# A change to a kernel

A Trainium2 kernel in Tile. Each change is traced through the code before it is run; then its result is given, and at the end why.

## The reference

~~~python
import numpy as np
def setup_inputs():
    n = 10_000_000
    num_segments = 10000
    return {
        "data": np.random.randn(n).astype(np.float32),
        "segment_ids": np.sort(np.random.randint(0, num_segments, n)),
    }
def reference(data: np.ndarray, segment_ids: np.ndarray) -> np.ndarray:
    num_segments = int(segment_ids.max()) + 1
    sums = np.zeros(num_segments, dtype=np.float32)
    counts = np.zeros(num_segments, dtype=np.float32)
    np.add.at(sums, segment_ids, data)
    np.add.at(counts, segment_ids, 1)
    return sums / np.maximum(counts, 1)
import numpy as _np_drawn
_drawn = setup_inputs
def setup_inputs():
    _np_drawn.random.seed(111897659)
    return _drawn()
~~~

## The kernel

This version passes the check below. Parts that the changes do not touch are left out, as marked.

~~~python
from collections import defaultdict
from contextlib import ExitStack
import concourse.bass as bass
import concourse.tile as tile
from concourse import bass_utils, mybir
from concourse.masks import make_identity
from concourse._compat import with_exitstack
FP32 = mybir.dt.float32
BF16 = mybir.dt.bfloat16
I32 = mybir.dt.int32
I64 = mybir.dt.int64
ALU = mybir.AluOpType
ACT = mybir.ActivationFunctionType
AX = mybir.AxisListType
P = 128
D = 78125
L = 875
S = 175
K = L // S
NR = 90
LAST = D - (NR - 1) * L
TAIL = LAST - S
W = S
WO = 232
HO = WO // 2
E = 20
NX = NR + E
FAR = float(1 << 18)
EVENS = list(range(0, 45, 2))
ODDS = list(range(1, 45, 2))
NE, NOD = len(EVENS), len(ODDS)
LEAD = 5
ORDER = EVENS[:LEAD]
for _i in range(NOD):
    ORDER.append(ODDS[_i])
    ORDER += EVENS[LEAD + _i : LEAD + _i + 1]
SEQ = [2 * t + k for t in ORDER for k in (0, 1)]
AT = {r: s for s, r in enumerate(SEQ)}
GROUPS = [(0, 1), (1, 3), (3, 6), (6, 9), (9, 12), (12, 15), (15, 18), (18, 21), (21, 23)]
X_PIECE = 26
Y_PIECE = 0
X_DATA = 32
PLAN = [
    (-7, 99, -21, -39, -32, -20, 3, 8, -11),
    (-9, 2, 0, 0, 1, 3, 2, 9, 9),
    (0, 99, 3, 4, 4, 3, 2, 11, 16),
    (1, 2, 9, 4, 6, 18, 3, 27, 27),
    (9, 99, 10, 23, 22, 29, 99, 36, 41),
    (20, 1, 28, 30, 35, 41, 2, 50, 53),
    (35, 3, 38, 48, 46, 44, 2, 61, 65),
    (46, 99, 47, 53, 58, 56, 1, 72, 76),
    (51, 99, 66, 68, 70, 70, 99, 77, 81),
]
POS = {
    "extend": (39, 2),
    "ext_rows": (34, -2),
    "keys": (40, 99),
    "keysx": (24, 3),
    "taxes": (36, 2),
    "counts0": (24, 2),
    "sums0": (58, 1),
    "head": (54, 2),
    "keys1": (43, 2),
    "counts1": (23, 3),
    "sums1": (62, 2),
    "place": (25, 2),
    "keys2": (45, -2),
    "check": (50, 99),
    "pick": (72, -2),
    "last": (53, 1),
    "counts2": (76, 3),
    "hits": (88, 2),
    "sums2": (76, 2),
    "spread2": (56, 1),
# ... lines 75 to 81 stand in the diff
    "late": (77, 99),
    "place0": (58, 1),
    "recheck": (70, 1),
    "spans": (74, -2),
    "total": (61, 1),
    "diags": (22, 99),
    "copied": (60, 2),
    "bounds": (62, 2),
# ... lines 90 to 103 stand in the diff
ND = 2 * SHIFT + 1
NT1 = 91
M1 = 7
R1 = 8 * M1 - 2
R2 = NR + 4
RM = 74
LATE = list(range(RM, NR, 4))[5 - LEAD :]
RE = 84
C1, CA, C2 = 31, 67, 48
class Later(Exception):
    pass
def general_path(tc, pool, ppool, data, segment_ids, out2d, ramp):
    nc = tc.nc
    CH, U = 125, 5
    HI, LO = 79, 128
    data_p = data.rearrange("(p d) -> p d", p=P)
    ids_p = segment_ids.rearrange("(p d) -> p d", p=P)
    acc = pool.tile([HI, 2 * LO], FP32, name="g_acc")
    nc.vector.memset(acc, 0.0)
    with tc.For_i(0, D, CH) as c:
        i64 = pool.tile([P, CH], I64, name="g_i64")
        dat = pool.tile([P, CH], FP32, name="g_dat")
        part = pool.tile([P, CH], I32, name="g_part")
        hi = pool.tile([P, CH], FP32, name="g_hi")
        lo = pool.tile([P, CH], FP32, name="g_lo")
        nc.sync.dma_start(out=i64, in_=ids_p[:, bass.ds(c, CH)])
        nc.sync.dma_start(out=dat, in_=data_p[:, bass.ds(c, CH)])
        low = i64.bitcast(I32)[:, 0 : 2 * CH : 2]
        nc.vector.tensor_scalar(
            out=part, in0=low, scalar1=7, scalar2=None, op0=ALU.arith_shift_right
        )
        nc.vector.tensor_copy(out=hi, in_=part)
        nc.vector.tensor_scalar(
            out=part, in0=low, scalar1=LO - 1, scalar2=None, op0=ALU.bitwise_and
        )
        nc.vector.tensor_copy(out=lo, in_=part)
        with tc.For_i(0, CH, U) as j:
            prod = ppool.tile([HI, 2 * LO], FP32, name="g_prod")
            for u in range(U):
                oh = pool.tile([P, HI], FP32, name="g_oh")
                ol = pool.tile([P, 2 * LO], FP32, name="g_ol")
                at = bass.ds(j + u, 1)
                nc.vector.tensor_scalar(
                    out=oh, in0=ramp[:, 0:HI], scalar1=hi[:, at], scalar2=None, op0=ALU.is_equal
                )
                nc.vector.tensor_scalar(
                    out=ol[:, 0:LO], in0=ramp[:, 0:LO], scalar1=lo[:, at], scalar2=None, op0=ALU.is_equal
                )
                nc.vector.tensor_scalar(
                    out=ol[:, LO : 2 * LO], in0=ol[:, 0:LO], scalar1=dat[:, at], scalar2=None, op0=ALU.mult
                )
                nc.tensor.matmul(out=prod, lhsT=oh, rhs=ol, start=u == 0, stop=u == U - 1)
            nc.vector.tensor_add(out=acc, in0=acc, in1=prod)
    cnt = pool.tile([HI, LO], FP32, name="g_cnt")
    nc.vector.tensor_scalar(out=cnt, in0=acc[:, 0:LO], scalar1=1.0, scalar2=None, op0=ALU.max)
    nc.vector.reciprocal(out=cnt, in_=cnt)
    nc.vector.tensor_mul(out=cnt, in0=cnt, in1=acc[:, LO : 2 * LO])
# ... lines 161 to 164 left out
def own_outputs(t, o):
    def at(off, ap):
        return bass.AP(o.tensor, o.offset + off, ap)
    return [
# ... lines 169 to 171 left out
        (t[7:120:8, 78:NO], at(SHIFT + 624, [[625, 15], [1, 1]])),
# ... lines 173 to 180 left out
):
# ... lines 182 to 189 left out
    cpool = ctx.enter_context(tc.tile_pool(name="cpool", bufs=1))
    dpool = ctx.enter_context(tc.tile_pool(name="dpool", bufs=16))
    gpool = ctx.enter_context(tc.tile_pool(name="gpool", bufs=1))
    fpool = ctx.enter_context(tc.tile_pool(name="fpool", bufs=1))
    ppool = ctx.enter_context(tc.tile_pool(name="ppool", bufs=1, space=bass.MemoryType.PSUM))
# ... lines 195 to 222 left out
    def view(ap, dims):
        return bass.AP(ap.tensor, ap.offset, [list(ap.ap[0])] + dims)
    nc.scalar.activation(
        out=gt32[:, :, 0 : 2 * WO : 2], in_=view(q5[:, 0, 0:1], [[0, RING], [0, WO]]), func=ACT.Copy
# ... lines 227 to 229 left out
    nc.gpsimd.iota(wb_i[:, 0 : NR - 1], pattern=[[L, NR - 1]], base=-S, channel_multiplier=D)
    nc.gpsimd.iota(wb_i[:, NR - 1 : NR], pattern=[[0, 1]], base=(NR - 1) * L - TAIL, channel_multiplier=D)
# ... lines 232 to 234 left out
    nc.gpsimd.iota(i_i, pattern=[[1, L]], base=S, channel_multiplier=0)
# ... lines 236 to 238 left out
    nc.gpsimd.iota(rp_i[:, 0:NR], pattern=[[L, NR]], base=-S, channel_multiplier=0)
    nc.gpsimd.iota(rp_i[:, NR:NX], pattern=[[L, E]], base=D - S, channel_multiplier=0)
# ... lines 241 to 243 left out
    nc.gpsimd.iota(ur_i, pattern=[[7, NX]], base=0, channel_multiplier=0)
# ... lines 245 to 247 left out
    nc.gpsimd.iota(pc_i, pattern=[[0, 1]], base=0, channel_multiplier=1)
# ... lines 249 to 254 left out
    nc.vector.tensor_scalar(
        out=plast, in0=pc, scalar1=float(P - 1), scalar2=1.0e6, op0=ALU.is_equal, op1=ALU.mult
# ... lines 257 to 259 left out
    nc.gpsimd.iota(sp_i, pattern=[[0, 1]], base=8 * SHIFT, channel_multiplier=625)
# ... lines 261 to 271 left out
    nc.gpsimd.iota(jj_i, pattern=[[1, P]], base=0, channel_multiplier=0)
# ... lines 273 to 284 left out
    FFP = cpool.tile([P, NX + 1], FP32, name="FFP")
    FF = FFP[:, 1:]
# ... lines 287 to 301 left out
    def own(t, i, j):
        return view(t[:, 4 * i : 4 * i + 1], [[4, j - i], [1, 2]])
    def odd(t, i, j):
        return view(t[:, 4 * i + 2 : 4 * i + 3], [[4, j - i], [1, 2]])
    def each(t, r, n):
        return view(t[:, r : r + 1], [[4, n]])
    def pair(t):
        return view(t[:, 0:1], [[2, NOD], [1, 2]])
    slots, queue, made = {}, [], set()
    def mark(what, rows):
        made.update((what, r) for r in rows)
    def need(what, rows):
        if not all((what, r) in made for r in rows):
            raise Later(what, [r for r in rows if (what, r) not in made])
# ... lines 316 to 334 left out
    def limits(a, b):
# ... lines 336 to 338 left out
        def s2():
            nc.vector.tensor_scalar(
                out=NB[:, a:b], in0=BT[:, a:b], scalar1=1.0, scalar2=None, op0=ALU.not_equal
            )
            mark('NB', range(a, b))
        return [s1, s2]
    def first_look(i, j):
        last = j == NE
# ... lines 347 to 352 left out
        def s1():
            v.tensor_reduce(
                out=e(SG), in_=view(pr32[:, 4 * i, 0:1], [[8 * K, j - i], [2 * K, 2], [2, K]]), axis=AX.X, op=ALU.add
            )
        def s2():
            v.scalar_tensor_tensor(
                out=e(ST), in0=view(pr32[:, 4 * i + 1, 0:1], [[8 * K, j - i], [2 * K, 2]]), scalar=float(K),
                in1=e(SG), op0=ALU.mult, op1=ALU.subtract,
            )
        def s3():
            need('NB', rows_of(i, j, 0))
            v.scalar_tensor_tensor(
                out=e(ST), in0=e(NB), scalar=FAR, in1=e(ST), op0=ALU.mult, op1=ALU.add
            )
        def s4():
            room(2 * (j - i))
            v.scalar_tensor_tensor(
                out=e(IDX), in0=e(ST), scalar=float(S), in1=e(wb), op0=ALU.mult, op1=ALU.add
            )
            if last:
                c = slice(NR - 1, NR)
                v.scalar_tensor_tensor(
                    out=IDX[:, c], in0=ST[:, c], scalar=float(TAIL), in1=wb[:, c], op0=ALU.mult, op1=ALU.add
                )
            for r in rows_of(i, j, 0):
                gather(r, W)
        def s5():
            v.scalar_tensor_tensor(
                out=e(YY), in0=e(ST), scalar=float(K + 1), in1=e(SG), op0=ALU.mult, op1=ALU.add
            )
            if last:
                v.tensor_scalar(
                    out=tl, in0=ST[:, NR - 1 : NR], scalar1=-1.0, scalar2=float(TAIL - S),
                    op0=ALU.add, op1=ALU.mult,
                )
        return [s0, s1, l2, s2, s3, s4, s5]
    def add_ids(r):
# ... lines 390 to 392 left out
        w = W if r % 4 < 2 else WO
        nc.scalar.activation(
            out=junk_a[:, 0:w], in_=gt32[:, slots[r], 0 : 2 * w : 2], func=ACT.Copy,
            accum_out=GS[:, r : r + 1],
        )
    def second_look(i, j):
        def s1():
            e = lambda t: own(t, i, j)
            need('GS', rows_of(i, j, 0))
            mark('KK', rows_of(i, j, 0))
            nc.vector.scalar_tensor_tensor(
                out=e(KK), in0=e(YY), scalar=float(S // K), in1=e(GS), op0=ALU.mult, op1=ALU.subtract
            )
            if j == NE:
                nc.vector.tensor_add(out=KK[:, NR - 1 : NR], in0=KK[:, NR - 1 : NR], in1=tl)
        return [s1]
    def prepare(i, j):
        def s1():
# ... lines 411 to 415 left out
            e.tensor_scalar(
                out=own(LN, i, j), in0=own(NB, i, j), scalar1=-1024.0 * FAR, scalar2=-3.0 * L,
                op0=ALU.mult, op1=ALU.add,
            )
            e.tensor_scalar(
                out=o(FB), in0=o(NB), scalar1=128.0 * FAR, scalar2=float(L - HO), op0=ALU.mult, op1=ALU.add
# ... lines 422 to 424 left out
            e.tensor_scalar(
                out=o(WV), in0=view(pr32[:, 4 * i + 2, 0:1], [[8 * K, n], [2 * K, 2]]),
                scalar1=float(WO), scalar2=float(WO), op0=ALU.mult, op1=ALU.add,
# ... lines 428 to 430 left out
    def bridge(i, j):
# ... lines 432 to 442 left out
        def s2():
            v.scalar_tensor_tensor(
                out=LL[:, i:j], in0=each(LK, 4 * i + 1, n), scalar=float(L), in1=each(LK, 4 * i, n),
                op0=ALU.add, op1=ALU.max,
            )
# ... lines 448 to 451 left out
        def s4():
            v.scalar_tensor_tensor(
                out=DD[:, i:j], in0=SM[:, i:j], scalar=-4.0, in1=DD[:, i:j], op0=ALU.add, op1=ALU.mult
            )
        def s5():
            v.scalar_tensor_tensor(
                out=each(CC, 4 * i + 2, n), in0=DD[:, i:j], scalar=-1.0 / 6.0, in1=LL[:, i:j],
                op0=ALU.mult, op1=ALU.add,
            )
            v.scalar_tensor_tensor(
                out=each(CC, 4 * i + 3, n), in0=DD[:, i:j], scalar=1.0 / 6.0, in1=RR[:, i:j],
                op0=ALU.mult, op1=ALU.add,
# ... lines 464 to 475 left out
        return [s1, s2, s3, s4, s5, s6, s7, s8]
    def bridged(i, j):
        def s1():
            need('GS', rows_of(i, j, 2))
            mark('KK', rows_of(i, j, 2))
            nc.vector.tensor_sub(out=odd(KK, i, j), in0=odd(ZV, i, j), in1=odd(GS, i, j))
        return [s1]
    def hits():
        def s1():
# ... lines 485 to 487 left out
            e.tensor_scalar(
                out=pair(uu), in0=view(pr32[:, 2, 0:1], [[8 * K, NOD], [2 * K, 2]]), scalar1=float(WO),
                scalar2=float(HO), op0=ALU.mult, op1=ALU.add,
            )
            e.tensor_tensor(out=pair(uu), in0=pair(uu), in1=o(GS), op=ALU.subtract)
            e.tensor_tensor(out=uu, in0=uu, in1=uu, op=ALU.mult)
            e.tensor_scalar(out=uu, in0=uu, scalar1=(HO - 0.5) ** 2, scalar2=None, op0=ALU.is_gt)
            mark('bad', [0])
            e.tensor_tensor(out=pair(bad[:, 2 * NX + 8 :]), in0=pair(uu), in1=o(BT), op=ALU.mult)
        return [s1]
    def total(t):
        n = min(2 * L, D - 2 * t * L)
        mark('T', [2 * t, 2 * t + 1])
        nc.scalar.activation(
            out=junk_a[:, 0:n], in_=tiles[t][:, 0:n], func=ACT.Copy, accum_out=T[:, 2 * t : 2 * t + 1]
        )
    def split(r):
        need('KK', [r])
        mark('A', [r])
        n = min(L, D - r * L)
        d = tiles[r // 2][:, (r % 2) * L : (r % 2) * L + n]
        nc.vector.scalar_tensor_tensor(
            out=junk_v[:, 0:n], in0=iota[:, 0:n], scalar=KK[:, r : r + 1], in1=d,
            op0=ALU.is_ge if r % 2 else ALU.is_lt, op1=ALU.mult,
            accum_out=(B if r % 2 else A)[:, r : r + 1],
        )
    def middles(a, b, w=2):
        n = len(range(a, b, w))
        def odd(t):
            return view(t[:, a + 1 : a + 2], [[w, n]])
        def even(t):
            return view(t[:, a : a + 1], [[w, n]])
        def s1():
            need('A', [*range(a, b, w), *range(a + 1, b, w)])
            need('T', range(a, b, w))
            nc.vector.tensor_sub(out=odd(A), in0=even(T), in1=even(A))
        def s2():
            nc.vector.tensor_sub(out=odd(A), in0=odd(A), in1=odd(B))
            mark('M', [*range(a, b, w), *range(a + 1, b, w)])
        return [s1, s2]
    base1 = cpool.tile([P, 1], FP32, name="base1")
    delta = cpool.tile([P, 1], FP32, name="delta")
    dm = cpool.tile([P, ND], FP32, name="dm")
    KEY = cpool.tile([P, NX + PAD], FP32, name="KEY")
    RB = cpool.tile([P, R2], FP32, name="RB")
    RX = cpool.tile([P, E], FP32, name="RX")
    PS = cpool.tile([P, R2 + 1], FP32, name="PS")
    PX = cpool.tile([P, E + 1], FP32, name="PX")
    MX = cpool.tile([P, E], FP32, name="MX")
    XX = cpool.tile([P, NX], FP32, name="XX")
    RF = cpool.tile([P, NX + PAD], FP32, name="RF")
    sel = cpool.tile([P, NT1 // 7, 7, 8], FP32, name="sel")
    tab = cpool.tile([P, NT1], FP32, name="tab")
    tax = cpool.tile([P, NT1], FP32, name="tax")
    DG = cpool.tile([P, ND, P], FP32, name="DG")
    acc = ppool.tile([P, NO], FP32, name="acc")
    KL = cpool.tile([P, R2 - R1], FP32, name="KL")
    pa = cpool.tile([P, CA - C1, RM - R1], FP32, name="pa")
    xa = cpool.tile([P, CA - C1, RM - R1], FP32, name="xa")
    pb = cpool.tile([P, NO - C2, R2 - RM], FP32, name="pb")
# ... lines 548 to 554 stand in the diff
    OUT = cpool.tile([P, NO], FP32, name="OUT")
    nc.vector.memset(RF, 0.0)
    bad = cpool.tile([P, 2 * NX + 8 + 2 * NOD], FP32, name="bad")
    for t in (tab, tax, add, nbw, bad):
        shape = [[0, n] for _, n in list(t.ap)[1:]]
        nc.scalar.activation(out=t, in_=view(q5[:, 0, 0:1], shape), func=ACT.Copy)
    nc.vector.memset(PS[:, 0:1], 0.0)
    nc.vector.memset(PX[:, 0:1], 0.0)
    nc.gpsimd.memset(KEY, -1000.0)
    j1 = cpool.tile([P, NX], FP32, name="j1")
    j2 = cpool.tile([P, NX], FP32, name="j2")
    jb = cpool.tile([P, 4], FP32, name="jb")
    vx = cpool.tile([P, 1], FP32, name="vx")
    bads = cpool.tile([P, 1], FP32, name="bads")
    badi = cpool.tile([P, 1], I32, name="badi")
    ext = ppool.tile([P, 5 * E + 1], FP32, name="ext")
    badp = ppool.tile([P, 1], FP32, name="badp")
    def windows(ap, m0, m1):
        return view(ap[:, 8 * m0 : 8 * m0 + 1], [[8, m1 - m0], [1, 7], [1, 8]])
    def positions(a, b):
        need('NB', range(a, b))
        mark('Q', range(a, b))
        nc.vector.scalar_tensor_tensor(
            out=QQ[:, a:b], in0=NB[:, a:b], scalar=-512.0 * FAR, in1=rp[:, a:b], op0=ALU.mult, op1=ALU.add
        )
    def extend():
        def s1():
            for f in middles(0, E):
                f()
            nc.vector.tensor_copy(out=V[:, 0 : E + 1], in_=VI[:, 0 : E + 1])
        def s2():
            need('KK', range(E))
            need('NB', range(E))
            need('M', range(E))
            mark('KK', range(NR, NX))
            sh = ident[:, 1 : P + 1]
            nc.tensor.matmul(
                out=ext[:, 0 : 5 * E], lhsT=sh, rhs=q5[:, :, PAD : PAD + E], start=True, stop=True
            )
            nc.tensor.matmul(
                out=ext[:, 5 * E : 5 * E + 1], lhsT=sh, rhs=V[:, E : E + 1], start=True, stop=True
            )
        def s3():
            mark('V', [0])
            nc.vector.tensor_copy(
                out=q5[:, :, PAD + NR : PAD + NX],
# ... lines 601 to 610 left out
        return [s1, s2, s3, s4, s5]
    def keys(a, b):
# ... lines 613 to 617 left out
        def s2():
            need('V', [] if b <= NR else [0])
            need('VI', range(a, b) if b <= NR else [])
            need('base1', [0])
            v = VI[:, a:b] if b <= NR else V[:, a:b]
            nc.vector.tensor_scalar(
                out=KEY[:, PAD + a : PAD + b], in0=v, scalar1=base1[:, 0:1], scalar2=None, op0=ALU.subtract
            )
            mark('KEY', range(a, b))
            if a == 0:
                nc.vector.tensor_sub(out=delta, in0=sp, in1=base1)
# ... lines 629 to 637 left out
        return [s1, s2, s3, s4]
    def checked(c):
        e = nc.vector
        e.scalar_tensor_tensor(
            out=bad[:, c], in0=j2[:, c], scalar=21.75 * 21.75, in1=BT[:, c], op0=ALU.is_gt, op1=ALU.mult
        )
    def tracks(c):
        nc.vector.scalar_tensor_tensor(
            out=j1[:, c], in0=KEY[:, PAD + c.start : PAD + c.stop], scalar=-8.0, in1=ur[:, c],
            op0=ALU.mult, op1=ALU.add,
        )
    def check():
        v = nc.vector
        c = 2 * NX
        def s1():
            need('KEY', [*range(RC), *range(NR, NX)])
            need('NB', [*range(RC), *range(NR, NX)])
# ... lines 655 to 659 left out
        def s2():
            v.tensor_mul(out=j2, in0=j1, in1=j1)
            v.tensor_sub(out=jb[:, 1:2], in0=V[:, R2 : R2 + 1], in1=V[:, NR : NR + 1])
        def s3():
            checked(slice(0, RC))
# ... lines 665 to 667 left out
        def s4():
            checked(slice(NR, NX))
            v.scalar_tensor_tensor(
                out=bad[:, c : c + 1], in0=pc, scalar=0.0, in1=jb[:, 0:1], op0=ALU.is_equal, op1=ALU.mult
# ... lines 672 to 687 left out
        return [s1, s2, s3, s4, s5, s6]
    def recheck():
        v = nc.vector
        c = 2 * NX
        x = slice(RC, RE)
        def s1():
            need('KEY', range(RC, RE))
# ... lines 695 to 697 left out
        def s2():
            v.tensor_mul(out=j2[:, x], in0=j1[:, x], in1=j1[:, x])
        def s3():
            v.scalar_tensor_tensor(
                out=bad[:, NX:c], in0=BT[:, 0:NX], scalar=-1.0, in1=BT[:, 0:NX], op0=ALU.add, op1=ALU.mult
            )
        def s5():
            mark('bad', [4])
            checked(x)
        return [s1, s2, s3, s5]
    def bounds():
        v = nc.vector
        c = 2 * NX
        def s1():
            need('VI', [RM])
            v.scalar_tensor_tensor(
                out=bad[:, c + 6 : c + 7], in0=sp, scalar=float(C2), in1=VI[:, RM : RM + 1],
                op0=ALU.add, op1=ALU.is_gt,
            )
        def s2():
            need('VI', [RM - 1])
            v.scalar_tensor_tensor(
                out=bad[:, c + 7 : c + 8], in0=sp, scalar=float(CA), in1=VI[:, RM - 1 : RM],
                op0=ALU.add, op1=ALU.is_le,
            )
            mark('bad', [5])
        return [s1, s2]
    def sentinel():
        m = NR * K + 1 - NPR
        nc.scalar.activation(
            out=pr_flat.bitcast(I32)[:, 2 * NPR : 2 * (NPR + m)].rearrange("p (a b) -> p a b", b=2),
            in_=view(snt32[:, 0:1], [[0, m], [1, 2]]), func=ACT.Copy,
        )
    def first_outputs():
        need('tab', [0])
        nc.sync.dma_start(out=out2d[0:SHIFT, :].rearrange("n u -> u n"), in_=tab[0:1, 0:SHIFT])
    def values():
        need('bad', [2])
        verdict_reg.append(nc.values_load(badi[0:1, 0:1], min_val=0, max_val=1))
    def verdict():
        def s1():
            need('bad', [0, 1, 4, 5])
            nc.scalar.activation(out=junk_a[:, 0 : 2 * NX + 8 + 2 * NOD], in_=bad, func=ACT.Copy, accum_out=bads)
            mark('bad', [3])
            nc.tensor.matmul(out=badp, lhsT=ones, rhs=bads, start=True, stop=True)
        def s2():
            need('bad', [3])
            mark('bad', [2])
            nc.vector.tensor_scalar(out=badi, in0=badp, scalar1=0.0, scalar2=None, op0=ALU.not_equal)
# ... lines 747 to 764 stand in the diff
        def s4():
            nc.vector.reciprocal(out=ct, in_=ct)
        def s5():
            c = min(b, NR)
            need('RF', [NR] if c < b else [])
            mark('RB', range(a, b))
            nc.vector.tensor_mul(out=RB[:, a:c], in0=BT[:, a:c], in1=ct[:, 0 : c - a])
            if c < b:
                nc.vector.tensor_mul(out=RB[:, c:b], in0=MX[:, 0 : b - c], in1=ct[:, c - a : n])
        return [s1, s2, s3, s4, s5]
    def sums(a, b, weigh=True):
        m1, m2 = middles(a, min(b, NR))
        def s2():
# ... lines 778 to 788 stand in the diff
            mark('RF', range(a, b))
            nc.vector.tensor_mul(out=RF[:, PAD + a : PAD + b], in0=FF[:, a:b], in1=RB[:, a:b])
        return [m1, m2, s2, s3, s4] if weigh else [m1, m2, s2, s3]
    def ext_rows():
        ps = fpool.tile([P, E], FP32, name="psx")
        bp = fpool.tile([P, E], FP32, name="bpx")
        ct = fpool.tile([P, E], FP32, name="ctx")
        x = slice(NR, NX)
        v = nc.vector
        def s1():
            need('V', [0])
            need('NB', range(NR, NX))
            v.tensor_add(out=ps, in0=rp[:, x], in1=KK[:, x])
            v.tensor_add(out=XX[:, x], in0=A[:, x], in1=q5[:, 4, PAD + NR - 1 : PAD + NX - 1])
        def s2():
            v.tensor_mul(out=bp, in0=ps, in1=BT[:, x])
            v.tensor_tensor_scan(
                out=FF[:, x], data0=NBP[:, x], data1=XX[:, x], initial=FFP[:, 0:1], op0=ALU.mult, op1=ALU.add
            )
        def s3():
            v.tensor_tensor_scan(
                out=PX[:, 1 : E + 1], data0=bp, data1=bp, initial=PX[:, 0:1], op0=ALU.max, op1=ALU.max
            )
        def s4():
            v.tensor_sub(out=ct, in0=ps, in1=PX[:, 0:E])
        def s5():
            v.tensor_scalar(out=ct, in0=ct, scalar1=1.0, scalar2=None, op0=ALU.max)
            v.scalar_tensor_tensor(
                out=MX, in0=PX[:, 0:E], scalar=0.0, in1=BT[:, x], op0=ALU.is_gt, op1=ALU.mult
            )
        def s6():
            v.reciprocal(out=ct, in_=ct)
        def s7():
            v.tensor_mul(out=RX, in0=ct, in1=MX)
        def s8():
            mark('RF', range(NR, NX))
            v.tensor_mul(out=RF[:, PAD + NR : PAD + NX], in0=FF[:, x], in1=RX)
            v.scalar_tensor_tensor(
                out=MX, in0=PX[:, 0:E], scalar=0.0, in1=BT[:, x], op0=ALU.is_equal, op1=ALU.mult
            )
        return [s1, s2, s3, s4, s5, s6, s7, s8]
    def select(m0, m1):
        def s1():
            if m1 * 8 > R1 + 2:
                need('KEY', range(NR, NX))
            else:
                need('KEY', range(max(8 * m0 - PAD, 0), 8 * m1 + 8 - 2 - PAD - 2))
            mark('SEL', range(m0, m1))
            nc.vector.tensor_tensor(
                out=sel[:, m0:m1], in0=windows(KEY, m0, m1),
                in1=view(jj[:, 7 * m0 : 7 * m0 + 1], [[7, m1 - m0], [1, 7], [0, 8]]), op=ALU.is_equal,
            )
        return [s1]
    def table(m0, m1, t):
        def s1():
# ... lines 844 to 848 left out
            nc.vector.tensor_tensor(
                out=sel[:, m0:m1], in0=sel[:, m0:m1], in1=windows(RF, m0, m1), op=ALU.mult
            )
        def s2():
            mark('tab' if t is tab else 'tax', range(m0, m1))
            nc.vector.tensor_reduce(
                out=t[:, 7 * m0 : 7 * m1].rearrange("p (m k) -> p m k", k=7), in_=sel[:, m0:m1],
                axis=AX.X, op=ALU.add,
            )
        return [s1, s2]
    T1, CE = 7 * M1, 7 * M1 - ND + 1
    def diags():
        def one(d):
            def f():
                need('dm', [0])
                mark('DG', [d])
                nc.scalar.activation(out=DG[:, d, :], in_=ident[:, 0:P], func=ACT.Copy, scale=dm[:, d : d + 1])
            return f
        return [one(d) for d in range(ND)]
    def place(c0, c1, t):
        def one(d):
            def f():
# ... lines 871 to 873 left out
                need('acc', [] if first else [0])
                mark('acc', [0])
                a, b = (0, NO) if first else (c0, c1)
                nc.tensor.matmul(
                    out=acc[:, a:b], lhsT=DG[:, d, :], rhs=t[:, a + d : b + d], start=first, stop=False
                )
                mark('place', [(t is tab, d)])
            return f
        return [one(d) for d in range(ND)]
    def pick(e, o, c0, n, a, b):
        w = b - a
        def s1():
            c = min(b, NR)
            need('VI', range(a, c))
            need('V', [0] if c < b else [])
            e.tensor_scalar(
                out=KL[:, a - R1 : c - R1], in0=VI[:, a:c], scalar1=sp[:, 0:1], scalar2=None, op0=ALU.subtract
            )
            if c < b:
                e.tensor_scalar(
                    out=KL[:, c - R1 : b - R1], in0=V[:, c:b], scalar1=sp[:, 0:1], scalar2=None,
                    op0=ALU.subtract,
                )
        def s2():
            mark('pick', range(a, b))
            k, j = view(KL[:, a - R1 : a - R1 + 1], [[0, n], [1, w]]), view(jj[:, c0 : c0 + 1], [[1, n], [0, w]])
            if e is nc.vector:
                e.tensor_tensor(out=o, in0=k, in1=j, op=ALU.is_equal)
            else:
                e.tensor_tensor(out=o, in0=k, in1=j, op=ALU.subtract)
                e.tensor_scalar(out=o, in0=o, scalar1=0.0, scalar2=None, op0=ALU.is_equal)
        return [s1, s2]
    def spread(a, b):
        def s1():
            need('FF', range(a, b))
            need('RB', range(a, b))
            nc.vector.tensor_mul(out=RG[:, a:b], in0=FF[:, a:b], in1=RB[:, a:b])
            mark('RG', [0])
        def part(k):
            def f():
                need('RG', [0])
                need('pick', range(a, b))
                need('place', [(i, d) for i in (False, True) for d in range(ND)])
                r = a + k
                nc.scalar.activation(
                    out=xa[:, :, k], in_=pa[:, :, k], func=ACT.Copy, scale=RG[:, r : r + 1]
                )
                nc.tensor.matmul(
                    out=acc[:, C1:CA], lhsT=ident[:, 0:P], rhs=xa[:, :, k], start=False, stop=r == b - 1
                )
                if r == b - 1:
                    mark('acc', [1])
            return f
        return [s1], [part(k) for k in range(b - a)]
    def copied():
# ... lines 929 to 935 stand in the diff
    def back(t):
        return view(t[:, NC - 1, NW - 1 : NW], [[-1, NC * NW]])
    def spans():
        def s1():
            need('NB', range(RM, R2))
# ... lines 941 to 946 stand in the diff
            e = nc.gpsimd
            need('pick', range(RM, R2))
# ... lines 949 to 955 stand in the diff
            )
        def s3():
            e = nc.gpsimd
            n = len(LATE)
            at = lambda k: view(gg[:, 0, LATE[0] - RM + k : LATE[0] - RM + k + 1], [[NW, NC], [4, n]])
            e.tensor_tensor(out=ga, in0=at(0), in1=at(1), op=ALU.subtract)
            e.tensor_tensor(out=gb, in0=at(2), in1=at(1), op=ALU.subtract)
            mark('G', [0])
        return [s1, s2, s3]
    def base():
        m = middles(RM + 2, NR, 4) + (middles(RM, LATE[0], 4) if LATE[0] > RM else [])
        x = slice(RM, R2)
        def s3():
            need('M', [*range(RM + 2, NR, 4), *range(RM, LATE[0], 4)])
            need('M', [RM - 1])
            assert not any((k, r) in made for k in 'AM' for r in LATE)
            nc.vector.tensor_add(out=XX[:, x], in0=A[:, x], in1=q5[:, 4, PAD + RM - 1 : PAD + R2 - 1])
        def s4():
            need('FF', [RM - 1])
            nc.vector.scalar_tensor_tensor(
                out=XX[:, RM : RM + 1], in0=NB[:, RM - 1 : RM], scalar=FF[:, RM - 1 : RM], in1=XX[:, RM : RM + 1],
                op0=ALU.mult, op1=ALU.add,
            )
# ... lines 979 to 986 stand in the diff
            nc.vector.tensor_reduce(out=most, in_=add, axis=AX.X, op=ALU.add)
# ... lines 988 to 994 stand in the diff
                if t == 1:
                    nc.scalar.activation(out=add[:, :, o + t], in_=weight, func=ACT.Copy, scale=k)
                else:
                    nc.gpsimd.tensor_scalar(
                        out=add[:, :, o + t], in0=weight, scalar1=k, scalar2=None, op0=ALU.mult
                    )
                mark('late', [(i, t)])
            return f
        return [
            product(A[:, r : r + 1], ga[:, :, i], 0), product(T[:, r : r + 1], gg[:, :, r + 1 - RM], 1),
            product(B[:, r + 1 : r + 2], gb[:, :, i], 2),
        ]
    def end(k, weight, to):
        def f():
            need('base', [0])
            nc.vector.scalar_tensor_tensor(out=to, in0=weight, scalar=k, in1=most, op0=ALU.mult, op1=ALU.add)
        return f
    def ends():
        i = len(LATE) - 1
        r = LATE[i]
        return [
            end(A[:, r : r + 1], ga[:, :, i], most), end(T[:, r : r + 1], gg[:, :, r + 1 - RM], most),
            end(B[:, r + 1 : r + 2], gb[:, :, i], OUT[:, C2:NO]),
        ]
    def finish():
        for i, (src, dst) in enumerate(own_outputs(OUT, out2d[0:1, :])):
            (nc.scalar if i % 2 else nc.sync).dma_start(out=dst, in_=src)
        with tc.If(verdict_reg[0] > 0):
            general_path(tc, fpool, ppool, data, segment_ids, out2d, jj)
    NT = NE + NOD
    nc.vector.memset(snt32[:, 0:1], NSEG)
    nc.vector.memset(snt32[:, 1:2], 0)
    after = defaultdict(list)
    chains = []
    def put(r, every, steps):
        chains.append(r)
        for i, f in enumerate(steps):
            after[r + (i // every if every > 0 else -every * i)].append((len(chains), f))
    def run(todo):
        held, rest = set(), []
        for c, f in todo:
            if c in held:
                rest.append((c, f))
                continue
            try:
                f()
            except Later:
                held.add(c)
                rest.append((c, f))
        return rest
    def mixed(p, q):
        out = []
        for i in range(max(len(p), len(q))):
            out += p[i : i + 1] + q[i : i + 1]
        return out
    verdict_reg = []
    assert 8 * (H1 - 1) + 12 <= Q1
    sums_at = defaultdict(list)
    def plan(rows, lo, hi):
        n = hi - lo + 1
        for k, r in enumerate(rows):
            sums_at[lo + k * n // len(rows)].append(r)
    for g, (i, j) in enumerate(GROUPS):
        if g < HEAD:
            put(-1, 99, first_look(i, j))
    head = len(after[-1])
    put(-1, 99, second_look(*GROUPS[0]))
    for g, (i, j) in enumerate(GROUPS):
        look, pace, early, adds, second, cross, pace2, crossed, close = PLAN[g]
        o0, o1 = max(i - 1, 0), j - 1
        if g >= HEAD:
# ... lines 1066 to 1079 stand in the diff
    put(*POS["keys"], keys(0, 48))
    put(*POS["keysx"], keys(NR, NX)[1:2] + select(M1, NT1 // 7))
    put(*POS["diags"], diags())
    put(*POS["taxes"], table(M1, NT1 // 7, tax))
    put(*POS["place0"], place(CE, NO, tax))
    put(*POS["counts0"], counts(0, Q1))
    put(*POS["sums0"], sums(0, Q1) + select(0, H1) + table(0, H1, tab))
    put(*POS["head"], [first_outputs])
    put(*POS["keys1"], keys(48, 72)[1:])
    put(*POS["counts1"], counts(Q1, R1))
    put(*POS["sums1"], mixed(sums(Q1, R1), select(H1, M1)) + table(H1, M1, tab))
    put(*POS["place"], place(0, T1, tab))
    put(*POS["keys2"], mixed(keys(72, RE)[1:], pick(nc.vector, pa, C1, CA - C1, R1, RM)))
    put(*POS["check"], check())
    put(*POS["pick"], pick(nc.gpsimd, pb, C2, NO - C2, RM, R2))
    put(*POS["recheck"], recheck())
    put(*POS["bounds"], bounds())
    put(*POS["spans"], spans())
    put(*POS["last"], [lambda: positions(RE, NR)])
    put(*POS["counts2"], counts(R1, RM))
    put(*POS["hits"], hits())
    put(*POS["sums2"], sums(R1, RM, False))
    p, q = spread(R1, RM)
    put(*POS["spread2"], p)
    put(*POS["spread3"], q)
    put(*POS["copied"], copied())
    put(*POS["drain"], [drained])
# ... lines 1107 to 1116 stand in the diff
        put(s, 99, [p, q])
        put(max(s, AT[r] + 2), 99, [u])
# ... lines 1119 to 1124 stand in the diff
    pieces += [(load_mids, (i, min(i + 6, NOD)), at(i + 1) - 0.1) for i in range(4, NOD, 6)]
    pieces += [(load_mids, (0, 4), 0.4)]
    pieces.sort(key=lambda p: p[2])
    totals_at = defaultdict(list)
    for s in range(0, NR, 2):
        totals_at[s if s < TS else max(TS, s - TL)].append(SEQ[s] // 2)
    late_sums, late_steps = [], []
    pnext = 0
    nt = 0
    for s in range(-60, NR):
        while pnext < len(pieces) and pieces[pnext][2] <= s + X_DATA:
            f, a, _ = pieces[pnext]
            f(*a)
            pnext += 1
        while nt < NT and 2 * nt <= s + X_DATA:
            load_data(ORDER[nt])
            nt += 1
        if s == -X_DATA:
            nc.scalar.dma_start(
                out=snt[0 : P - 1, :],
                in_=segment_ids[D : N].rearrange("(p d) -> p d", d=D)[:, 0:1],
            )
        if s == -1:
            late_steps = run(after[s][:head])
        if s >= -1:
            late_sums = run(late_sums + [(0, lambda r=r: add_ids(r)) for r in sums_at[s]])
        if s == -1:
            late_steps = run(late_steps + after[s][head:])
        if s >= 0:
            for t in totals_at[s]:
                total(t)
            split(SEQ[s])
            late_steps = run(late_steps + after[s])
    assert not late_sums and not late_steps
    finish()
_INS = ['data', 'segment_ids']
_OUTS = [((10000,), 'float32')]
def kernel(**inputs):
    import numpy as _np
    import concourse.bacc as _bacc
    import concourse.tile as _tile
    from concourse import mybir as _mybir
    from concourse.bass_utils import run_bass_kernel_spmd as _run
    nc = _bacc.Bacc("TRN2", target_bir_lowering=False, num_devices=1)
    arrays, args = {}, []
    for name in _INS:
        a = _np.ascontiguousarray(inputs[name])
# ... lines 1172 to 1183 left out
~~~

## The check

Each version is built for the chip and then run in the instruction-level simulator with its race detector on. The run must end, and the outputs must be finite and agree with the reference within bounds. A version can fail by a data race, a semaphore race, a deadlock, NaN or inf, wrong values, a read of memory that it has not written, or a refusal by the build. The simulator fills memory that was never written with NaN and refuses most reads of bytes that still belong to an earlier tile. Tile gives a tile its slot at its first write; tiles of one tag take their slots in the order in which the code first writes them, while other ready work may be reordered; a deadlock over slots is found when the kernel is built.

## Change 1, to the kernel above

~~~diff
--- before.py
+++ after.py
@@ -75,7 +75,6 @@
     "counts3": (56, 3),
     "verdict": (70, 99),
     "verdict1": (87, -2),
-    "values": (89, -2),
     "weights": (82, 4),
     "base": (66, 1),
     "base2": (83, 1),
@@ -90,14 +89,18 @@
     "spread3": (63, 99),
     "drain": (80, 1),
     "sentinel": (9, 1),
+    "scan": (83, 4),
 }
 HEAD = 2
+LOOK2 = 7
+EACH = 3
 EARLY = 9
 Q1 = 44
 H1 = 5
 TS = 81
 TL = 11
 RC = 72
+HALVES = 2
 RING = 18
 NO = 79
 SHIFT = 6
@@ -548,7 +551,8 @@
     gg = cpool.tile([P, NO - C2, R2 - RM], FP32, name="gg")
     ga = cpool.tile([P, NO - C2, len(LATE)], FP32, name="ga")
     gb = cpool.tile([P, NO - C2, len(LATE)], FP32, name="gb")
-    add = cpool.tile([P, NO - C2, R2 - RM + 1 + 3 * (len(LATE) - 1)], FP32, name="add")
+    NA = (R2 - RM) >> HALVES
+    add = cpool.tile([P, NO - C2, NA + 1 + 3 * (len(LATE) - 1)], FP32, name="add")
     most = cpool.tile([P, NO - C2], FP32, name="most")
     nbw = cpool.tile([P, NO - C2, R2 - RM], FP32, name="nbw")
     RG = cpool.tile([P, R2], FP32, name="RG")
@@ -747,18 +751,18 @@
         return [s1, s2]
     def counts(a, b):
         n = b - a
-        ps = fpool.tile([P, n], FP32, name="ps")
-        ct = fpool.tile([P, n], FP32, name="ct")
+        ps = fpool.tile([P, n], FP32, name=f"ps{a}")
+        ct = fpool.tile([P, n], FP32, name=f"ct{a}")
         def s1():
             need('KK', range(a, b))
             need('Q', range(a, b))
             nc.vector.tensor_add(out=ps, in0=KK[:, a:b], in1=QQ[:, a:b])
         def s2():
+            need('PS', range(0, a))
             nc.vector.tensor_tensor_scan(
                 out=PS[:, a + 1 : b + 1], data0=ps, data1=ps, initial=PS[:, a : a + 1],
                 op0=ALU.max, op1=ALU.max,
             )
-            need('PS', range(0, a))
             mark('PS', range(a, b))
         def s3():
             nc.vector.tensor_sub(out=ct, in0=ps, in1=PS[:, a:b])
@@ -778,11 +782,11 @@
             need('M', range(max(a - 1, 0), min(b, NR)))
             nc.vector.tensor_add(out=XX[:, a:b], in0=A[:, a:b], in1=q5[:, 4, PAD + a - 1 : PAD + b - 1])
         def s3():
+            need('FF', range(0, a))
             nc.vector.tensor_tensor_scan(
                 out=FF[:, a:b], data0=NBP[:, a:b], data1=XX[:, a:b], initial=FFP[:, a : a + 1],
                 op0=ALU.mult, op1=ALU.add,
             )
-            need('FF', range(0, a))
             mark('FF', range(a, b))
         def s4():
             need('RB', range(a, b))
@@ -929,7 +933,7 @@
         def s1():
             need('acc', [1])
             mark('halves', [0])
-            nc.scalar.activation(out=add[:, :, NW], in_=acc[:, C2:NO], func=ACT.Copy)
+            nc.scalar.activation(out=add[:, :, NA], in_=acc[:, C2:NO], func=ACT.Copy)
             nc.scalar.activation(out=OUT[:, 0:C2], in_=acc[:, 0:C2], func=ACT.Copy)
         return [s1]
     NW, NC = R2 - RM, NO - C2
@@ -941,6 +945,7 @@
             nc.gpsimd.tensor_copy(
                 out=nbw[:, :, 0 : NW - 1], in_=view(NB[:, RM : RM + 1], [[0, NC], [1, NW - 1]])
             )
+            mark('spans', [0])
         return [s1]
     def weights():
         def s1():
@@ -949,7 +954,10 @@
             need('RB', range(RM, R2))
             need('NB', range(RM, R2))
             e.tensor_tensor(out=pb, in0=pb, in1=view(RB[:, RM : RM + 1], [[0, NC], [1, NW]]), op=ALU.mult)
-        def s2():
+            mark('W', [0])
+        def s2():
+            need('W', [0])
+            need('spans', [0])
             nc.vector.tensor_tensor_scan(
                 out=back(gg), data0=back(nbw), data1=back(pb),
                 initial=PX[:, 0:1], op0=ALU.mult, op1=ALU.add,
@@ -979,8 +987,14 @@
         def s5():
             need('G', [0])
             nc.gpsimd.tensor_tensor(
-                out=add[:, :, 0:NW], in0=gg, in1=view(XX[:, RM : RM + 1], [[0, NC], [1, NW]]), op=ALU.mult
-            )
+                out=pb, in0=gg, in1=view(XX[:, RM : RM + 1], [[0, NC], [1, NW]]), op=ALU.mult
+            )
+            w = NW
+            for k in range(HALVES):
+                h = (w + 1) // 2
+                o = add[:, :, 0 : w - h] if k == HALVES - 1 else pb[:, :, 0 : w - h]
+                nc.gpsimd.tensor_tensor(out=o, in0=pb[:, :, 0 : w - h], in1=pb[:, :, h:w], op=ALU.add)
+                w = h
         def s6():
             need('halves', [0])
             need('late', [(i, t) for i in range(len(LATE) - 1) for t in range(3)])
@@ -988,7 +1002,7 @@
             mark('base', [0])
         return m + [s3, s4, s5, s6]
     def late(i):
-        r, o = LATE[i], NW + 1 + 3 * i
+        r, o = LATE[i], NA + 1 + 3 * i
         def product(k, weight, t):
             def f():
                 need('G', [0])
@@ -1066,14 +1080,18 @@
             put(look, pace, first_look(i, j))
         if g:
             plan(rows_of(i, j, 0), adds, second)
-            put(second, 1, second_look(i, j))
+            put(max(second, min(cross, AT[4 * i] - 1)) if g <= LOOK2 else second, 1, second_look(i, j))
         else:
             plan(rows_of(i, j, 0), -1, -1)
         if o0 < o1:
             put(early, 99, prepare(o0, o1))
             put(cross, pace2, bridge(o0, o1))
             plan(rows_of(o0, o1, 2), crossed, close)
-            put(close, 1, bridged(o0, o1))
+            if g <= EACH:
+                for t in range(o0, o1):
+                    put(max(close, AT[4 * t + 2] - 1), 1, bridged(t, t + 1))
+            else:
+                put(max(close, AT[4 * o0 + 2] - 1) if g <= LOOK2 else close, 1, bridged(o0, o1))
     put(*POS["sentinel"], [sentinel])
     put(*POS["extend"], extend())
     put(*POS["ext_rows"], ext_rows())
@@ -1107,10 +1125,11 @@
     put(*POS["counts3"], counts(RM, R2))
     put(*POS["verdict"], verdict()[:1])
     put(*POS["verdict1"], verdict()[1:])
-    put(*POS["weights"], weights())
+    p = weights()
+    put(*POS["weights"], p[:1])
+    put(*POS["scan"], p[1:])
     put(*POS["base"], base()[:-3])
     put(*POS["base2"], base()[-3:-1])
-    put(*POS["values"], [values])
     for i, r in enumerate(LATE[:-1]):
         p, q, u = late(i)
         s = max(AT[r] + 1, POS["late"][0])
@@ -1119,6 +1138,7 @@
     put(*POS["total"], base()[-1:])
     put(NR - 2, 99, ends()[:2])
     put(NR - 1, 99, ends()[2:])
+    put(NR - 1, 99, [values])
     assert max(after) <= NR - 1
     at = lambda i: max(AT[4 * i] - X_PIECE, 0.5 + (i - 1) * Y_PIECE) if i else -99
     pieces = [(load_probes, (i,), at(i)) for i in range(NE)]
~~~

### Trace

**Step 1, the hunks in order.**
- POS loses "values" and gains "scan": (83, 4). New constants LOOK2 = 7, EACH = 3, HALVES = 2.
- `add` shrinks its last dimension from NW + 1 + 3·(len(LATE)−1) to NA + 1 + 3·(len(LATE)−1).
- `counts` gives `ps` and `ct` names that hold `a`, so each call has its own fpool tag. `need('PS')` and `need('FF')` move before their scans.
- `copied` writes column NA. `spans` marks 'spans'. `weights` s1 marks 'W', and s2 needs both.
- `base` s5 writes the product to `pb`, folds it twice, and ends in `add`. `late` offsets use NA.
- `second_look` and `bridged` are placed later. `weights` is split into two chains. `values` moves to the end of step NR − 1.

**Step 2, columns of `add`.** R2 = 94 and RM = 74, so NW = 20. LATE is range(74, 90, 4)[0:] = 74, 78, 82, 86. NA = 20 >> 2 = 5, and the width is 5 + 1 + 9 = 15. Folding starts at w = 20. At k = 0, h = 10 and pb[0:10] = pb[0:10] + pb[10:20]. At k = 1, w = 10 and h = 5, so `o = add[:, :, 0 : 5]` receives pb[0:5] + pb[5:10]. Each of the 20 products is counted once. `copied` fills column 5. `late` has o = 6, 9, 12 with t = 0..2, which fills 6 to 14. All 15 columns are written before `tensor_reduce(out=most, in_=add ...)`, which still needs 'halves' and all nine 'late' marks. Nothing is missed or doubled.

**Step 3, is `pb` free when s5 overwrites it?** Its readers after `pick` has filled it are weights s1 (in place, GpSimd) and the scan `data1=back(pb)` on Vector. s5 has `need('G', [0])`, and 'G' is marked after the scan is emitted, so the write follows the read in program order. Tile tracks the write-after-read between GpSimd and Vector. `pb` and `gg` both have shape [P, 31, 20]. The first fold has output equal to in0 element by element, and in1 is disjoint. The Trainium skill's GPSIMD page warns about consecutive Pool instructions when a different core wrote the partitions; here each core reads only its own 16 partitions. All operands are SBUF FP32, legal for GpSimd.

**Step 4, does s6 follow s5?** s5 marks nothing. It is due at step 84. s6 needs late (2, 2), from r = 82. AT[82] = 86, so u is put at 88. In the run at 88 the total chain is tried first and held, and s6 runs at 89. By then s5 has been emitted, provided G exists at 84, which step 7 settles.

**Step 5, positions.** ORDER starts with even tiles 0, 2, 4, 6, 8, then alternates. So AT[4i] = 2i for i < 5 and 4i − 8 afterwards; AT[4t+2] = 10 + 4t up to t = 18, then 84, 86, 88. `split(SEQ[s])` is called outside `run`, so a missing 'KK' would raise an uncaught `Later`. That makes the delays the place to check.

second_look:
- g1: max(1, min(3, 1)) = 1, row 4 is split at 2.
- g2: max(4, min(3, 5)) = 4, row 12 at 6.
- g3: max(6, min(18, 15)) = 15, row 24 at 16.
- g4: max(22, min(29, 27)) = 27, row 36 at 28; its sums are all at 23.
- g5: 39, row 48 at 40.
- g6: stays 46, sums at 48, row 60 at 52.
- g7: stays 58, row 72 at 64.

Every delayed one lies at or before `cross` (g3 15 ≤ 18, g4 27 ≤ 29, g5 39 ≤ 41), so the bridge chain finds what it found before. The start of bridge s1 is left out.

**Step 6, bridged.**
- g1: t = 0 at 9 (split at 10), t = 1 at 13 (split at 14).
- g2: t = 2, 3, 4 at 17, 21, 25, splits at 18, 22, 26.
- g3: t = 5, 6, 7 at 29, 33, 37, splits at 30, 34, 38.
- g4: max(41, 41) = 41. g5: 53. g6: 65.
- g7: max(76, 77) = 77, row 70 split at 78.
- g8: unchanged at 81, row 82 at 86.

The ranges o0..o1 are covered with no gap or repeat. The single-group view has shape [[4, 1], [1, 2]], still rows 4t+2 and 4t+3. GS sums end by `close`, so no need is held. No split meets a missing 'KK'.

**Step 7, does g7's delay of one step break the tail?** counts(54, 74) from 76 is held on KK 70. At 77 the held list runs before `bridged`, so all its steps come out at 78, marking PS and RB. sums(54, 74) needs A[71], split at 79, so it runs at 79 as it would have anyway. RG follows at 80, and `spread` and `copied` by 81. base's `middles` needs A[89] at 81; s3 needs M[73] (79) and runs at 81, before A[74] appears at 82, so the assert on LATE holds.

counts(74, 94) needs KK 86 (81) and runs at 82; PS 0..73 is complete, so the moved `need` passes. weights s1 stands at 82 after it in the list, RB is marked, and 'W' is set. At 83 the scan chain finds W and 'spans' (marked at 74), sets G, and precedes base2 and late(0), which were put later. s5 runs at 84. This confirms step 4.

**Step 8, the moved needs.** Formerly a scan could be emitted and then raise `Later`, to be emitted again. Now it is emitted once, after its predecessors have been marked. The initial values `PS[:, a : a + 1]` and `FFP[:, a : a + 1]` are written then.

**Step 9, the end.** hits at 88 marks bad[0] after verdict s1 has been held. At 89 verdict s1, then s2, then s6 and the first two ends run from the held list; after[89] gives the last end, then values. 'bad' [2] exists, and `verdict_reg` is filled before `finish()`. The last end reads B[:, 87], split at 89 before the run. Nothing remains for the final assert. The body of `drained` is left out; no printed line it could need has moved later in effect.

**Step 10, tags and space.** ps and ct tiles for a = 0, 44, 54, 74 total a few hundred bytes more per partition. `add` falls by 31 · 15 · 4 = 1860 bytes. Separate tags also remove slot waits between the calls.

**Step 11, weighing.** No fault was found. The riskiest new access is the reuse of `pb` in s5, closed by `need('G', [0])` after the scan with Tile's dependency tracking. The next is the delayed KK, closed by the `- 1` against AT. Left-out lines (bridge s1, room, drained) hold the residual risk. The forecast is a pass.

Verdict before the run: it passes the check (chance of passing: 91 in 100).

### Result

The version passed the check. It also gave the right result on a Trainium2 chip.

## Why change 1 passed

A near version gave wrong values:

~~~text
output 0 (10000,): relative error 5.555e+02 (under 2e-2 is asked for); farthest at (3125,): -160.72061157226562 for -0.0879463404417038
~~~

From that version to this one (the hunks that bear on the fault; 3 others are left out):

~~~diff
--- before.py
+++ after.py
@@ -38,55 +38,54 @@
 AT = {r: s for s, r in enumerate(SEQ)}
 GROUPS = [(0, 1), (1, 3), (3, 6), (6, 9), (9, 12), (12, 15), (15, 18), (18, 21), (21, 23)]
-X_PIECE = 24
-Y_PIECE = 0.75
-X_DATA = 26
+X_PIECE = 26
+Y_PIECE = 0
+X_DATA = 32
 PLAN = [
-    (2, 99, 7, -11, 1, -6, 99, 13, 2),
-    (-2, 1, -1, 0, 0, 3, 2, 9, 9),
-    (-1, 99, 3, 3, 4, 4, 2, 10, 17),
-    (1, 2, 13, 5, 10, 18, 99, 28, 28),
-    (8, 2, 22, 21, 24, 29, 99, 37, 41),
-    (21, 2, 28, 31, 32, 40, 3, 52, 52),
-    (33, 2, 41, 43, 47, 52, 3, 59, 64),
-    (46, 2, 47, 53, 56, 57, 1, 69, 74),
-    (55, 3, 65, 66, 68, 69, 99, 76, 81),
+    (-7, 99, -21, -39, -32, -20, 3, 8, -11),
+    (-9, 2, 0, 0, 1, 3, 2, 9, 9),
+    (0, 99, 3, 4, 4, 3, 2, 11, 16),
+    (1, 2, 9, 4, 6, 18, 3, 27, 27),
+    (9, 99, 10, 23, 22, 29, 99, 36, 41),
+    (20, 1, 28, 30, 35, 41, 2, 50, 53),
+    (35, 3, 38, 48, 46, 44, 2, 61, 65),
+    (46, 99, 47, 53, 58, 56, 1, 72, 76),
+    (51, 99, 66, 68, 70, 70, 99, 77, 81),
 ]
 POS = {
-    "extend": (30, 1),
-    "ext_rows": (45, 99),
-    "keys": (35, 99),
-    "keysx": (40, 2),
-    "taxes": (50, -2),
-    "counts0": (50, 2),
-    "sums0": (61, 1),
-    "head": (72, 99),
-    "keys1": (51, 3),
-    "counts1": (54, 1),
-    "sums1": (63, 1),
-    "place": (71, 1),
-    "keys2": (60, 3),
-    "check": (61, -2),
-    "pick": (77, 2),
-    "last": (77, 2),
-    "counts2": (76, 1),
-    "hits": (82, -2),
-    "sums2": (79, 2),
-    "spread2": (81, 1),
-    "counts3": (81, 3),
-    "verdict": (86, -2),
-    "verdict1": (87, 1),
-    "values": (89, 2),
-    "weights": (82, 1),
-    "base": (81, 99),
-    "base2": (85, 1),
-    "late": (87, -2),
-    "place0": (72, 1),
-    "recheck": (80, 1),
-    "diags": (38, 1),
-    "spread3": (81, 4),
-    "copied": (86, 1),
-    "bounds": (70, 1),
-    "spans": (74, 3),
-    "total": (88, 99),
+    "extend": (39, 2),
+    "ext_rows": (34, -2),
+    "keys": (40, 99),
+    "keysx": (24, 3),
+    "taxes": (36, 2),
+    "counts0": (24, 2),
+    "sums0": (58, 1),
+    "head": (54, 2),
+    "keys1": (43, 2),
+    "counts1": (23, 3),
+    "sums1": (62, 2),
+    "place": (25, 2),
+    "keys2": (45, -2),
+    "check": (50, 99),
+    "pick": (72, -2),
+    "last": (53, 1),
+    "counts2": (76, 3),
+    "hits": (88, 2),
+    "sums2": (76, 2),
+    "spread2": (56, 1),
+    "counts3": (56, 3),
+    "verdict": (70, 99),
+    "verdict1": (87, -2),
+    "weights": (82, 4),
+    "base": (66, 1),
+    "base2": (83, 1),
+    "late": (77, 99),
+    "place0": (58, 1),
+    "recheck": (70, 1),
+    "spans": (74, -2),
+    "total": (61, 1),
+    "diags": (22, 99),
+    "copied": (60, 2),
+    "bounds": (62, 2),
+    "spread3": (63, 99),
     "drain": (80, 1),
     "sentinel": (9, 1),
@@ -94,12 +93,12 @@
 }
 HEAD = 2
-LOOK2 = 8
-EACH = 0
-EARLY = 3
+LOOK2 = 7
+EACH = 3
+EARLY = 9
 Q1 = 44
 H1 = 5
-TS = 80
-TL = 4
-RC = 48
+TS = 81
+TL = 11
+RC = 72
 HALVES = 2
 RING = 18
@@ -947,4 +946,5 @@
                 out=nbw[:, :, 0 : NW - 1], in_=view(NB[:, RM : RM + 1], [[0, NC], [1, NW - 1]])
             )
+            mark('spans', [0])
         return [s1]
     def weights():
@@ -955,5 +955,8 @@
             need('NB', range(RM, R2))
             e.tensor_tensor(out=pb, in0=pb, in1=view(RB[:, RM : RM + 1], [[0, NC], [1, NW]]), op=ALU.mult)
-        def s2():
+            mark('W', [0])
+        def s2():
+            need('W', [0])
+            need('spans', [0])
             nc.vector.tensor_tensor_scan(
                 out=back(gg), data0=back(nbw), data1=back(pb),
~~~

The easiest place to break is the Vector scan in `weights()`. It reads `pb`, which s1 must first multiply by `RB` on GpSimd. The two steps are now separate chains, and `run` holds only the chain that raised `Later`, so once s1 is held, nothing but `need('W', [0])` keeps the scan behind it.

The near version lacks that line. With `LOOK2 = 8`, group 8 puts `bridged` at max(81, AT[82] − 1) = 85. `counts(RM, R2)` needs those `KK` rows. The held list runs first, so it and weights s1 come no earlier than 86. The scan, put at 83, goes out anyway and builds `gg` from bare 0/1 picks. Tile then orders the late multiply after that read, so there is no race, only finite wrong values.

The message fits but names no step. An unweighted `gg` omits both the reciprocal count and the `BT` factor. The value is about 1827 times the right one, and a segment holds about 1000 elements; rows without a boundary being picked as well is the likely reason for the rest.

Here `LOOK2 = 7` leaves `bridged` at 81, the counts at 82, s1 at 82 and the scan at 83. The emission rule comes from the code. The new guards with `LOOK2 = 8` are not run.

The trace in hindsight. The forecast was right. Step 7 decided it: counts at 82, s1 marks 'W' at 82, the scan follows at 83. It checked the order through both the positions and the `need`. Its step list for late placements was sound, since group 8 stays at 81.

Step 5 is false in "its sums at 48" for group 6, "g6: stays 46, sums at 48". `plan` gets n = 46 − 48 + 1 = −1, so only k = 0 lands at 48 and the other rows at 47. `second_look` waits on 'GS', so nothing changes.

Step 9 has a false order in "At 89 verdict s1, then s2, then s6". The total chain has been held since 61 and the verdict chain since 70, so s6 is tried first at 89 and runs before verdict s1. The two do not depend on each other, so nothing changes.

The left-out bridge s1, `room` and `drained` were open doubts; the pass settles them for this schedule.

To carry over. When a chain of deferred emission steps is split in two, check that the second chain has its own guard for every buffer the first one rewrites. Then recount when the first can really run after any placement constant moves.
